# A change to a kernel

A Trainium2 kernel in raw Bass. Each change is traced through the code before it is run; then its result is given, and at the end why.

## The inputs

From the reference program:

~~~python
D_MODEL = 1024
BATCH = 1
SEQ = 512
DEPTH = 1
DEC_BATCH = 8
DEC_SEQ = 8
PAST_LEN = 4096
PAGE_SIZE = 128
N_META = 16
D_LRU = 1024
LRU_BLOCKS = 16
LRU_BW = D_LRU // LRU_BLOCKS
LRU_CONV = 4
LRU_C = 8.0
ML_HEADS = 4
D_ML = 1024
ML_DH = D_ML // ML_HEADS
MLSTM_CHUNK = 64
D_FF = 2816
FFN_CONV = 3
N_IN = D_LRU + 4 * D_ML + 2 * ML_HEADS + 2 * D_MODEL
EPS = 1e-6
kernel_name = "hawk_mlstm_parallel_gated_convffn_step"
~~~

The reference program's inputs, by name, type and shape:

~~~text
x_prompt: float32 [1, 512, 1024]
x_sample: float32 [8, 8, 1024]
state_lru_conv: float32 [1, 8, 3, 1024]
state_lru_h: float32 [1, 8, 1024]
state_mlstm_C: float32 [1, 8, 4, 256, 256]
state_mlstm_n: float32 [1, 8, 4, 256]
state_mlstm_m: float32 [1, 8, 4]
state_ffn_conv: float32 [1, 8, 2, 5632]
meta_tokens: float32 [16, 1024]
norm1_g: float32 [1, 1024]
w_in: float32 [1, 1024, 7176]
b_in: float32 [1, 7176]
lru_conv_w: float32 [1, 4, 1024]
lru_conv_b: float32 [1, 1024]
lru_w_r: float32 [1, 16, 64, 64]
lru_b_r: float32 [1, 1024]
lru_w_i: float32 [1, 16, 64, 64]
lru_b_i: float32 [1, 1024]
lru_lambda: float32 [1, 1024]
mlstm_head_g: float32 [1, 1024]
w_branch_a: float32 [1, 1024, 1024]
w_branch_b: float32 [1, 1024, 1024]
w_out: float32 [1, 1024, 1024]
norm2_g: float32 [1, 1024]
w_up: float32 [1, 1024, 5632]
ffn_conv_w: float32 [1, 3, 5632]
ffn_conv_b: float32 [1, 5632]
w_down: float32 [1, 2816, 1024]
final_g: float32 [1024]
~~~

## The kernel

This version passes the check below. Parts that the changes do not touch are left out, as marked.

~~~python
import numpy as np
import concourse.bass as bass
from concourse import mybir
from contextlib import ExitStack
F32 = mybir.dt.float32
F32R = mybir.dt.float32r
ALU = mybir.AluOpType
ACT = mybir.ActivationFunctionType
AX = mybir.AxisListType
ds = bass.ds
D = 1024
P = 128
# ... lines 13 to 29 left out
UPT = 2 * FF // P
# ... lines 31 to 91 left out
def proj_slot(h, n):
    return TILES["proj", h, n] % 2 if h else (T_HEAD0 + n) % 2
def main_tile(g):
    if g < 16:
        return T_U + g
    return TILES["proj", 0, g - 16] if g < 24 else T_WA + g - 24
TW = TT * P
PAIR = 2 * LS
VW = DH + 1
VE = DH + 2
SPILL = (2, 6, 7)
def his(h, what, c=0):
    if c == 0:
        return 11 * h + ("values", "probs").index(what) + 1
    return 11 * h + 3 * c + ("state", "probs", "queries").index(what)
def lows(h, what, c=0):
    if c == 0:
        return 15 * h + ("values", "probs", "keys").index(what) + 1
    return 15 * h + 4 * c + ("state", "probs", "keys", "queries").index(what)
ORDER = (0, 2, 4, 6, 1, 3, 5, 7)
NKW, NZ = TT + 2, TT + NB
C_SLOTS = NB
def z_of_keys(kappa):
    h, j = divmod(kappa, NKW)
    return NZ * h + (j + 1 if j < TT else TT + 4 * (j - TT + 1))
T_WB = T_NEXT
T_OUT = T_WB + 8
T_FFN = T_OUT + 8
FC_SET = P // 18
FC = -(-UPT // FC_SET)
TB = 4 * T
SLOT = 4 * HK * P
WS = P + 16
LINE = 256
SHIFT = 192
UP0 = FW - 1
US0 = UP0 + SEQ
UG = FW - 1 + LS
UW_F = US0 + UG * NS
CV_N = SEQ + UG * NB
NPAIR = UPT // 2
QK = KT // 2
QN = QK * P
QT = (TD + 2) // 2 + 1
QS = T - QT - M0
UH_F = SEQ + UP0 - QS
GROUP, LAG, GROUPS = 4, 5, 6
RING = 7
def group_size(g):
    return min(GROUP, NPAIR - GROUP * g)
def down_at(i):
    g, step = divmod(i - LAG, GROUP)
    return (g, 2 * step) if 0 <= g < GROUPS - 2 and i < NPAIR else None
def weight_order():
# ... lines 146 to 161 stand in the diff
    yield "T4", NPAIR - 1
    yield "D", g0, 1
    yield "D", g0, 2
    for m in range(3):
        yield "D", g1, m
    for m in range(3, 8):
        yield "D", g0, m
        yield "D", g1, m
PIECES = tuple(weight_order())
UNIT = {key: n for n, key in enumerate(PIECES)}
DOWN = tuple(key for key in PIECES if key[0] == "D")
DOWN_AT = {key: n for n, key in enumerate(DOWN)}
QUARTER = {"B11": 0, "B21": 1, "T1": 2, "B22": 3, "T3": 4}
X_FIRST = {"B11": 1, "T3": 2}
X_LATER = {"B21": 1, "T1": 2, "T2": 3, "T4": 4, "B22": 5}
def x_count(op, k):
    return 2 * k + X_FIRST[op] if op in X_FIRST else 2 * QK + 5 * k + X_LATER[op]
FINAL = 8 * (GROUPS - 2)
PE_ONCE = {name: n + 1 for n, name in enumerate(("rms_turned", "gate_psum", "gate_summed", "lc_done", "gt_done", "n_turned", "ssum_done", "fc_done"))}
ACT_ONCE = {name: n + 1 for n, name in enumerate(("rms_copied", "lam_exp", "gate_copied", "gate_evicted", "gate_exp", "lc_ready", "guard_ready", "n_ready", "frms", "fc_evicted"))}
def pair_in(i):
# ... lines 183 to 189 stand in the diff
    return SPLIT_AT[key]
def unit_done(*key):
    return T_FFN + UNIT[key] + 1
def down_out_count(n):
    return T_FFN + n
# ... lines 195 to 207 stand in the diff
    yield "T2", 0
    yield "T4", 0
    for i in range(NPAIR + 1):
        if 0 < i < NPAIR:
            yield "T4", i
        if i + 1 < NPAIR:
            yield "T3", i + 1
        if i + 1 < NPAIR:
            yield "T1", i + 1
        if i + 1 < NPAIR:
            yield "T2", i + 1
def copy_order():
    for i in range(NPAIR + 1):
        if i < NPAIR:
            yield "P1", i
        if i < NPAIR:
            yield "P5", i
        if i < NPAIR:
            yield "P2", i
def tap_order():
    for i in range(NPAIR + 1):
        if i:
            yield "gate", i - 1
        if i:
            yield "value", i - 1
def numbered(keys):
    return {key: n + 1 for n, key in enumerate(keys)}
ADDED = numbered(key for key in sum_order() if key[0] != "C21")
SCALED = numbered(sum_order())
READY = numbered(key for key in sum_order() if key[0] in ("C21", "C22"))
WEIGHT_SUM = numbered(weight_sum_order())
COPIED = numbered(copy_order())
TAPPED = numbered(tap_order())
class Chain:
    def __init__(self, eng, sem):
        self.eng, self.sem, self.base, self.n = eng, sem, 0, 0
    def __call__(self, ins):
        ins.then_inc(self.sem, 1)
        self.n += 1
        return ins
    def wait(self):
        self.eng.wait_ge(self.sem, self.base + self.n)
    def link(self, ins):
        self(ins)
        self.wait()
    def loop(self, first, last, per, body):
        start = self.n
        with self.eng.Fori(first, last) as i:
            self.base = start + per * (i - first)
            self.n = 0
            body(i)
            assert self.n == per, (self.n, per)
        self.base, self.n = 0, start + per * (last - first)
def grouped(ap, g):
# ... lines 262 to 269 left out
def hybrid_layer(nc, a, o):
    w_in, b_in = a["w_in"][0], a["b_in"][0]
    ctx = ExitStack()
    with ctx:
# ... lines 274 to 390 left out
        s_one, s_two, s_five = sb("sum_one", [P, QT], r), sb("sum_two", [P, QT], r + 1184), sb("part_five", [P, QT], r + 2 * 1184)
# ... lines 392 to 394 left out
        later_sum = {op: sb(f"weight_sum_{op}", [P, QN], r + 4 * QN * n) for n, op in enumerate(("T2", "T4"))}
# ... lines 396 to 398 left out
        x_ops = ("B11", "T3", "B21", "T1", "T2", "T4", "B22")
# ... lines 400 to 416 left out
        def piece(key):
            if key[0] == "D":
                return dst[DOWN_AT[key] % 2][:, 0:P * group_size(key[1])]
            if key[0] in ("T2", "T4"):
                return later_sum[key[0]][:, :] if key[1] else fst[0][:, ("T2", "T4").index(key[0])]
# ... lines 422 to 501 left out
        def acc(i, op):
            return {"B21": acc_b, "T1": acc_c, "B22": acc_c}[op] if op in ("B21", "T1", "B22") else acc_a[i % 2]
# ... lines 504 to 513 left out
        piece_split_dve = sem("piece_split_dve")
        pair_loaded = [sem("pair_loaded0"), sem("pair_loaded1")]
        w_hi, w_lo, piece_rounded, piece_split = sem("w_hi"), sem("w_lo"), sem("piece_rounded"), sem("piece_split")
# ... lines 517 to 554 left out
        d_loaded, t_done, part_copied = [sem("d_loaded0"), sem("d_loaded1")], sem("t_done"), sem("part_copied")
        sum_added, sum_scaled, val_conv, hist_done = sem("sum_added"), sem("sum_scaled"), sem("val_conv"), sem("hist_done")
        up_ready, tap_done = sem("up_ready"), sem("tap_done")
# ... lines 558 to 575 left out
        def _(sp):
# ... lines 577 to 775 left out
                        for j in range(2):
                            store_blocks(j, kdram, k_stored, 4 * (h + 1))
                c_load(h, 6)
                c_load(h, 7)
                next_load(h, 0)
                if h + 1 < HEADS:
                    load_tokens(h + 1, kt[(h + 1) % 2][:, :, :], kdram, k_stored, kt_in[(h + 1) % 2])
                    sp.wait_ge(vt_in[h % 2], moved(h))
                    for j in range(2):
                        store_blocks(j, vdram, v_stored, 4 * (h + 1) + 2)
                sp.wait_ge(z_evicted, NZ * h + TT)
                sp.dma_start(o["p_mlstm_C"][0, 0, h].rearrange("(i p) v -> p i v", p=P), cp[h % 2][:, :, 0:DH]
                             ).then_inc(cp_out, 16)
                if h + 1 == HEADS:
                    sp.wait_ge(x_spill, 48)
                    sp.dma_start(merged[:, SPILL[0]:SPILL[2], M0:], mdram).then_inc(x_spill, 16)
                for idx in range(4):
                    c_store(h, idx)
                next_load(h, 1)
                if h + 1 < HEADS:
                    load_tokens(h + 1, vt[(h + 1) % 2][:, :, 0:DH], vdram, v_stored, vt_in[(h + 1) % 2])
                if h + 1 < HEADS:
                    for idx in range(4):
                        c_load(h + 1, idx)
                for idx in range(4, 8):
                    c_store(h, idx)
                if h + 2 < HEADS:
                    c_load(h + 1, 4)
                    c_load(h + 1, 5)
                    spread_load(h + 2)
            for j in (2, 3):
                sp.wait_ge(w_lo, B_WB + j - 1)
                load(B_WB + j, (B_WB + j) % 2, wb, slice(P * j, P * j + P))
            sp.wait_ge(head_done, 2 * HEADS)
            sp.wait_ge(cp_out, 16 * HEADS)
            for n in range(C_SLOTS):
                sp.wait_ge(c_out[n], 16 * HEADS)
            sp.wait_ge(hb_lo, 8)
            sp.wait_ge(x_spill, 16)
            sp.wait_ge(rms_out, 16)
            sp.dma_start(flat(resid[:, :, :]), xdram).then_inc(x2_in, 16)
            for i in range(2, 4):
                for j in range(2):
                    b = B_WB + 2 * i + j
                    sp.wait_ge(w_lo, b - 1)
                    load(b, (B_WB + j) % 2, wb, slice(256 * i + 128 * j, 256 * i + 128 * j + P))
                if i == 2:
                    sp.dma_start(rrow[:, :], rdram.rearrange("(o t) -> o t", o=1)[:, 0:T].to_broadcast([P, T])
                                 ).then_inc(x2_in, 16)
            sp.wait_ge(act_once, ACT_ONCE["n_ready"])
            sp.dma_start(o["p_mlstm_n"].rearrange("l b h (i p) -> (l b h i) p", p=P), n_rows[0:8, :]).then_inc(n_out, 16)
            sp.dma_start(o["s_mlstm_n"].rearrange("l b h (i p) -> (l b h i) p", p=P), n_rows[8:72, :]).then_inc(n_out, 16)
            w_up, w_down = a["w_up"][0], a["w_down"][0]
            def load_pair(i):
# ... lines 830 to 838 stand in the diff
            def load_down(g, m):
                n = DOWN_AT["D", g, m]
                if n >= 2:
                    sp.wait_ge(piece_split, split_done(*DOWN[n - 2]))
                sp.dma_start(dst[n % 2][:, 0:P * group_size(g)].rearrange("p (k m) -> p k m", m=P),
                             w_down.rearrange("(k p) m -> p k m", p=P)[:, GROUP * g:GROUP * g + group_size(g), P * m:P * m + P]
                             ).then_inc(d_loaded[n % 2], 16)
            for f in range(8):
                if f == 4:
                    sp.wait_ge(m_done, 8)
                    load_pair(0)
                b = B_OUT + f
                sp.wait_ge(w_lo, b - 1)
                load(b, b % 2, a["w_out"][0], slice(P * f, P * f + P))
            sp.wait_ge(sq_added, 8)
            sp.wait_ge(x2_lo, x_count("B22", QK - 1))
            load_pair(1)
            for i in range(1, NPAIR):
                d = down_at(i + 1)
                if d:
                    load_down(*d)
                if i + 1 < NPAIR:
                    load_pair(i + 1)
                if d:
                    load_down(d[0], d[1] + 1)
            sp.wait_ge(n_out, 32)
            for key in DOWN[FINAL:]:
                load_down(key[1], key[2])
            def fc_store(j):
                def blocks(rows_):
                    c = rows_.rearrange("r (ft c) -> r ft c", c=P)
                    return c[:, j:UPT:FC_SET]
                n, r0 = len(range(j, UPT, FC_SET)), 18 * j
                sp.dma_start(blocks(o["p_ffn_conv"][0, 0]), fout[r0:r0 + 2, 0:n]).then_inc(f_out, 16)
                sp.dma_start(blocks(o["s_ffn_conv"][0].rearrange("b j c -> (b j) c")), fout[r0 + 2:r0 + 18, 0:n]
                             ).then_inc(f_out, 16)
            def store_feature(m):
                sp.wait_ge(y_turned, m + 1)
                for a_ in range(4):
                    d0 = P * m + 32 * a_
                    sp.dma_start(ydram.rearrange("(b t) d -> t b d", t=32)[:, :, d0:d0 + 32],
                                 y_blocks[m % 3][32 * a_:32 * a_ + 32, :].rearrange("p (b f) -> p b f", f=32)
                                 ).then_inc(y_stored[m % 3], 16)
            for m in range(4):
                store_feature(m)
            sp.wait_ge(act_once, ACT_ONCE["fc_evicted"])
            for m in range(4, 6):
                store_feature(m)
            for n in range(3):
                sp.wait_ge(y_stored[n], 16 * 4 * 2)
            sp.dma_start(y[:, 0:TT - 1, 0:6 * P], ydram[0:SEQ, 0:6 * P].rearrange("(i p) d -> p i d", p=P)
                         ).then_inc(y_in, 16)
            sp.dma_start(y[0:TD - SEQ, TT - 1, 0:6 * P], ydram[SEQ:TD, 0:6 * P]).then_inc(y_in, 16)
            for j in range(FC_SET):
# ... lines 893 to 905 left out
        def _(pool):
# ... lines 907 to 971 left out
            for n, key in enumerate(PIECES):
                if key[0] in SPLIT_BY_DVE:
                    continue
                pool.wait_ge(piece_rounded, rounded(*key))
                pool.tensor_tensor(in_blocks(flo[n % RING], key), packed(piece(key)),
                                   in_blocks(fhi[n % RING], key).bitcast(F32), ALU.subtract).then_inc(piece_split, 1)
        @block.scalar
        def _(act):
# ... lines 980 to 1295 left out
            def ahead(*key):
                if UNIT[key] + RING < len(PIECES):
                    piece_hi(UNIT[key] + RING)
# ... lines 1299 to 1303 left out
            for f in range(8):
# ... lines 1305 to 1309 left out
                if f < QK:
                    x_high("B11", k_, one, f)
                    act.activation(xsum[:, k_], two, ACT.Copy, scale=gain(f))
                    act.wait_ge(x2_sum, f + 1)
                    x_high("T3", k_, xdiff[:, :], f)
                else:
                    n = QK + 3 * k_
                    x_high("B21", k_, one, f)
                    act.wait_ge(x2_sum, n + 1)
                    x_high("T1", k_, xsum[:, k_])
                    act.wait_ge(x2_sum, n + 2)
                    x_high("T2", k_, xdiff[:, :])
                    x_high("T4", k_, two, f)
                    act.wait_ge(x2_sum, n + 3)
                    x_high("B22", k_, xfour[:, :])
                if f:
                    act.wait_ge(sq_added, f)
                act.activation(xsq[:, :], resid[:, f, M0:], ACT.Square).then_inc(xsq_done, 1)
                if f == 4:
                    piece_hi(0)
                    piece_hi(1)
                elif f == 6:
                    piece_hi(2)
                    piece_hi(3)
            act.wait_ge(tile_done, T_OUT + 8)
            act.wait_ge(w_lo, B_FFN)
            for n in range(4, RING):
                if n == 5:
                    act.wait_ge(pe_once, PE_ONCE["ssum_done"])
                    act.activation(rbc[:, :], of(wide[1], M0), ACT.Sqrt, scale=1.0 / D, bias=eps).then_inc(act_once, 1)
                piece_hi(n)
            hist = cols[:, C_FC:C_FC + P * NB].rearrange("p (b c) -> p b c", c=P)
            def history(i, j):
                ft = i + UPT // 2 * j
                if i:
                    act.wait_ge(gate_conv if j else val_conv, i)
                act.activation(grouped(up[:, j, US0:UW_F - UG], UG)[:, :, 0:FW - 1], hist[:, :, ft:ft + UPT + 1:UPT], ACT.Copy
                               ).then_inc(hist_done, 1)
            def part_one(i):
                act.wait_ge(tile_done, unit_done("B11", i))
                if i:
                    act.wait_ge(sum_added, ADDED["C11", i - 1])
                act.activation(s_one[:, 0:QS], acc(i, "B11")[:, 0:QS], ACT.Copy).then_inc(part_copied, 1)
            def part_five(i):
                act.wait_ge(tile_done, unit_done("T1", i))
                if i:
                    act.wait_ge(sum_added, ADDED["C22", i - 1])
                act.activation(s_five[:, :], acc(i, "T1"), ACT.Copy).then_inc(part_copied, 1)
            def part_two(i):
                act.wait_ge(tile_done, unit_done("T2", i))
                if i:
                    act.wait_ge(sum_added, ADDED["C12", i - 1])
                act.activation(s_two[:, 0:QS], acc(i, "T2")[:, 0:QS], ACT.Copy).then_inc(part_copied, 1)
# ... lines 1363 to 1368 stand in the diff
                act.activation(cv[j], up[:, j, 0:CV_N], ACT.Identity,
                               scale=cols[:, C_FCW[0] + ft:C_FCW[0] + ft + 1], bias=cols[:, C_FCB + ft:C_FCB + ft + 1]
                               ).then_inc(tap_done, 1)
            def gelu(i):
                act.wait_ge(gate_conv, i + 1)
                act.activation(cv[1], cv[1], ACT.Gelu_apprx_tanh).then_inc(gelu_done, 1)
            def product_hi(i):
                g, k_ = divmod(i, GROUP)
                act.wait_ge(prod_done, i + 1)
                if g >= 2:
                    act.wait_ge(tile_done, unit_done("D", g - 2, 7))
                act.activation(gh[g % 2][:, k_, 0:SEQ], cv[1][:, 0:SEQ], ACT.Copy).then_inc(g_hi, 1)
                act.activation(gh[g % 2][:, k_, SEQ:], sample_product, ACT.Copy).then_inc(g_hi, 1)
            history(0, 0)
            history(0, 1)
            for i in range(NPAIR):
                d = down_at(i)
                part_one(i)
# ... lines 1387 to 1410 stand in the diff
                    history(i, 1)
            def square(m):
                act.wait_ge(tile_evicted, down_out_count(FINAL + m + 1))
                if m >= 3:
                    act.wait_ge(fin_acc, m - 2)
                act.activation((facc if m == 0 else fsq[1 + m % 2])[:, META:T], resid[:, m, META:], ACT.Square
                               ).then_inc(fin_sq, 1)
                act.wait_ge(fin_sq, m + 1)
                act.activation(resid[:, m, META:], resid[:, m, META:], ACT.Copy,
                               scale=cols[:, C_FG + m:C_FG + m + 1]).then_inc(fin_gain, 1)
            i, g0, g1 = NPAIR - 1, GROUPS - 2, GROUPS - 1
            first_tap(i, 1)
            ahead("D", g0, 0)
            gelu(i)
            ahead("T4", i)
            first_tap(i, 0)
            ahead("D", g0, 1)
            ahead("D", g0, 2)
            product_hi(i)
            ahead("D", g1, 0)
            ahead("D", g1, 1)
            square(0)
            ahead("D", g1, 2)
            square(1)
            ahead("D", g0, 3)
            square(2)
            ahead("D", g1, 3)
            ahead("D", g0, 4)
            square(3)
            full = UPT // FC_SET
            rest = 18 * (UPT - FC_SET * full)
            act.wait_ge(pe_once, PE_ONCE["fc_done"])
            st(act.activation(flat(fout[:, 0:full]), bank2(0)[0:18 * FC_SET, 0:P * full], ACT.Copy))
            st.wait()
            act.activation(fout[0:rest, full], bank2(0)[0:rest, P * full:P * full + P], ACT.Copy
                           ).then_inc(act_once, 1)
            for m in range(4, 7):
                square(m)
            act.activation(misc[:, 205:206], eps, ACT.Sqrt)
            act.wait_ge(fin_acc, 5)
            for n, (t0, t1) in enumerate(((META, CUT), (CUT, T))):
                act.wait_ge(fin_first, n + 1)
                act.activation(fsq[2][:, t0:t1], resid[:, 7, t0:t1], ACT.Square).then_inc(fin_sq, 1)
            def root(n):
                i0, i1 = (0, 2) if n == 0 else (2, TT)
                act.wait_ge(fin_sum, n + 1)
                act.activation(rmsf[:, i0:i1], fsum[n], ACT.Sqrt, scale=1.0 / D, bias=eps).then_inc(fin_root, 1)
            root(0)
            for i in range(TT):
                n = P if i < TT - 1 else TD - SEQ
                if i == 2:
                    root(1)
                act.wait_ge(fin_rms, 1 if i < 2 else 2)
# ... lines 1464 to 1466 left out
        def _(dve):
# ... lines 1468 to 1936 left out
            def weight_sum_two(i):
                w = fst[i % 2]
                dve.wait_ge(t_done, WEIGHT_SUM["T1", i])
                if i == 0:
                    dve.wait_ge(piece_split, split_done("B11", 0))
                elif i == 1:
                    dve.wait_ge(tile_done, T_OUT + 8)
                else:
                    dve.wait_ge(piece_split, split_done("T2", i - 1))
                tt(piece(("T2", i)), w[:, 2], w[:, 3], ALU.subtract).then_inc(t_done, 1)
            def weight_sum_four(i):
                dve.wait_ge(t_done, WEIGHT_SUM["T2", i])
                if i == 0:
                    dve.wait_ge(piece_split, split_done("B21", 0))
                elif i > 1:
                    dve.wait_ge(piece_split, split_done("T4", i - 1))
                tt(piece(("T4", i)), fst[i % 2][:, 1], piece(("T2", i)), ALU.add).then_inc(t_done, 1)
# ... lines 1954 to 1964 left out
            for f in range(8):
# ... lines 1966 to 1971 left out
                if f < QK:
                    tt(xdiff[:, :], one, two, ALU.subtract).then_inc(x2_sum, 1)
                    x_low("B11", k_, one, f)
                    x_low("T3", k_, xdiff[:, :], f)
                else:
                    n = QK + 3 * k_
                    dve.wait_ge(x2_hi, x_count("T3", k_))
# ... lines 1979 to 1983 left out
                    x_low("B21", k_, one, f)
                    x_low("T1", k_, xsum[:, k_])
                    x_low("T2", k_, xdiff[:, :])
                    x_low("T4", k_, two, f)
                    dve.wait_ge(x2_sum, n + 3)
                    x_low("B22", k_, xfour[:, :])
# ... lines 1990 to 2011 left out
            def weight_low(*key):
                n = UNIT[key]
                dve.wait_ge(piece_rounded, rounded(*key))
                tt(in_blocks(flo[n % RING], key), packed(piece(key)), in_blocks(fhi[n % RING], key).bitcast(F32), ALU.subtract
                   ).then_inc(piece_split_dve, 1)
# ... lines 2017 to 2022 left out
            def sum_one_one(i):
                b = acc(i, "B21")[:, 0:QS]
                dve.wait_ge(part_copied, COPIED["P1", i])
                dve.wait_ge(tile_done, unit_done("B21", i))
                tt(b, s_one[:, 0:QS], b, ALU.add).then_inc(sum_added, 1)
                dve.wait_ge(sum_added, ADDED["C11", i])
                if i:
                    dve.wait_ge(val_conv, i)
                tt(up[:, 0, 0:QS], b, rbc[:, 0:QS], ALU.mult).then_inc(sum_scaled, 1)
            def sum_one_two(i):
                c = acc(i, "B22")[:, 0:QS]
                dve.wait_ge(part_copied, COPIED["P2", i])
                dve.wait_ge(tile_done, unit_done("B22", i))
                tt(c, s_two[:, 0:QS], c, ALU.add).then_inc(sum_added, 1)
                dve.wait_ge(sum_added, ADDED["C12", i])
                if i:
                    dve.wait_ge(gate_conv, i)
                tt(up[:, 1, 0:QS], c, rbc[:, 0:QS], ALU.mult).then_inc(sum_scaled, 1)
            def second_half(i, j, z):
                st(tt(up[:, j, QS:US0], z[:, 0:UH_F], rtwo[:, 0:UH_F], ALU.mult))
                ins = tt(sample_rows(up[:, j])[:, :, FW - 1:], grouped(z[:, UH_F:QT], LS), grouped(rtwo[:, UH_F:QT], LS),
                         ALU.mult)
                ins.then_inc(sum_scaled, 1)
                dve.wait_ge(sum_scaled, SCALED["C22" if j else "C21", i])
                last_rows(i, j)
            def sum_two_two(i):
                b = acc(i, "B21")
                dve.wait_ge(part_copied, COPIED["P5", i])
                dve.wait_ge(tile_done, unit_done("T3", i))
                dve.wait_ge(sum_scaled, SCALED["C11", i])
                tt(b, s_five[:, :], acc(i, "T3"), ALU.add).then_inc(sum_added, 1)
                dve.wait_ge(sum_added, ADDED["C22", i])
                second_half(i, 1, b)
            def two_one(i):
                dve.wait_ge(tile_done, unit_done("T4", i))
                second_half(i, 0, acc(i, "T4"))
            def other_taps(i, j):
                ft, U, c_ = i + UPT // 2 * j, up[:, j], cv[j]
                w = [cols[:, C_FCW[m] + ft:C_FCW[m] + ft + 1] for m in range(FW)]
                dve.wait_ge(tap_done, TAPPED["gate" if j else "value", i])
                st.link(mul_add(c_, U[:, 1:1 + CV_N], w[1], c_))
                mul_add(c_, U[:, 2:2 + CV_N], w[2], c_).then_inc(gate_conv if j else val_conv, 1)
            def sample_conv(c_):
                return bass.AP(c_.tensor, c_.offset + US0, [c_.ap[0], [UG, NB], [1, LS]])
            def product(i):
                dve.wait_ge(gelu_done, i + 1)
                dve.wait_ge(val_conv, i + 1)
                st(tt(grouped(sample_product, LS), sample_conv(val_taps[:, :]), sample_conv(cv[1]), ALU.mult))
                st.wait()
                tt(cv[1][:, 0:SEQ], cv[0][:, 0:SEQ], cv[1][:, 0:SEQ], ALU.mult).then_inc(prod_done, 1)
            def product_lo(i):
                g, k_ = divmod(i, GROUP)
                dve.wait_ge(g_hi, 2 * i + 1)
                st(tt(gl[g % 2][:, k_, 0:SEQ], cv[1][:, 0:SEQ], gh[g % 2][:, k_, 0:SEQ].bitcast(F32), ALU.subtract))
                st.wait()
                dve.wait_ge(g_hi, 2 * i + 2)
                tt(gl[g % 2][:, k_, SEQ:], sample_product, gh[g % 2][:, k_, SEQ:].bitcast(F32), ALU.subtract).then_inc(g_lo, 1)
            def down_evict(g, m):
                dve.wait_ge(tile_done, unit_done("D", g, m))
                tt(resid[:, m, META:], of_down(down_out(g, m), META), resid[:, m, META:], ALU.add).then_inc(tile_evicted, 1)
            st.wait()
# ... lines 2084 to 2114 stand in the diff
            product(i - 1)
            product_lo(i - 1)
            for m in range(7):
                down_evict(GROUPS - 1, m)
                if m == 0:
                    for b_ in (facc, fsq[2], f7):
                        st(dve.memset(b_[:, 0:META], 0.0))
                        st(dve.memset(b_[:, T:FIN], 0.0))
                    st.wait()
                if m >= 2:
                    accumulate(m - 1)
                if m < 6:
                    dve.wait_ge(fin_gain, m + 1)
                    if m > 2:
                        dve.wait_ge(y_stored[m % 3], 16 * 4)
                    dve.transpose(y_blocks[m % 3][:, :], resid[:, m, META:]).then_inc(y_turned, 1)
            z = down_out(GROUPS - 1, 7)
            accumulate(6)
            dve.wait_ge(tile_done, unit_done("D", GROUPS - 1, 7))
            for t0, t1 in ((META, CUT), (CUT, T)):
                tt(resid[:, 7, t0:t1], of_down(z, t0, t1), resid[:, 7, t0:t1], ALU.add).then_inc(fin_first, 1)
            for n, (t0, t1) in enumerate(((META, CUT), (CUT, T))):
                dve.wait_ge(fin_first, n + 1)
                ts(f7[:, t0:t1], resid[:, 7, t0:t1], cols[:, C_FG + 7:C_FG + 8], None, ALU.mult).then_inc(fin_last, 1)
            dve.wait_ge(fin_sq, 9)
            dve.wait_ge(fin_acc, 6)
            tt(facc[:, CUT:T], facc[:, CUT:T], fsq[2][:, CUT:T], ALU.add).then_inc(fin_acc, 1)
            def inverse(n):
                i0, i1 = (0, 2) if n == 0 else (2, TT)
                dve.wait_ge(fin_root, n + 1)
                dve.reciprocal(rmsf[:, i0:i1], rmsf[:, i0:i1]).then_inc(fin_rms, 1)
            inverse(0)
            dve.wait_ge(y_in, 32)
            for i in range(TT):
                n = P if i < TT - 1 else TD - SEQ
                if i == 2:
                    inverse(1)
                dve.wait_ge(fin_rms, 1 if i < 2 else 2)
                ts(y[0:n, i, 0:6 * P], y[0:n, i, 0:6 * P], rmsf[0:n, i:i + 1], None, ALU.mult).then_inc(y_dve, 1)
        @block.tensor
        def _(pe):
            def begin(t):
                if not isinstance(t, int) or t >= 2:
                    pe.wait_ge(tile_evicted, t - 1)
            def split_product(z, slot, kn, xh_, xl_, wait_k=None, ks=None, weight=None, m0=0):
                wh, wl = weight or (whi[:, slot], wlo[:, slot])
                for kk in ks or range(kn):
                    if wait_k:
                        wait_k(kk)
                    for m, (w, x) in enumerate(((wh, xh_), (wh, xl_), (wl, xh_))):
                        for t0, t1 in halves(m0):
                            x_ = x[:, kk, t0:t1] if t0 else early(x, kk, t1)
                            last = pe.matmul(of(z, t0 or -2, t1), w[:, kk * WS:kk * WS + P], x_,
                                             start=kk == 0 and m == 0, stop=kk == kn - 1 and m == 2)
# ... lines 2169 to 2468 left out
                    mix(11)
                score(0)
                fill(h + 1, 0)
                for c in range(TT):
                    values(c)
                    if c < 4:
                        score(c + 1)
                        fill(h + 1, c + 1)
            for f in range(2):
                gemm(B_WB + f, T_WB + f, (B_WB + f) % 2, (T_WB + f) % 2, KT, xh, xl,
                     None if f else lambda kk: pe.wait_ge(hb_lo, kk + 1))
            pe.wait_ge(z_evicted, NZ * HEADS)
            pe.wait_ge(y_evicted, 5 * HEADS)
            pe.transpose(by[0:72, 0:P], nst[:, :, :].rearrange("p b n -> p (b n)"), ident[:, :]).then_inc(pe_once, 1)
            for f in range(2, 8):
                t = T_WB + f
                gemm(B_WB + f, t, (B_WB + f) % 2, t % 2, KT, xh, xl)
                if f == 4:
                    pe.wait_ge(act_once, ACT_ONCE["n_ready"])
            for f in range(8):
                gemm(B_OUT + f, T_OUT + f, (B_OUT + f) % 2, (T_OUT + f) % 2, KT, mh, ml,
                     None if f else lambda kk: pe.wait_ge(m_lo, kk + 1))
            def up_product(op, i, first):
                n, z = UNIT[op, i], acc(i, op)
                w, l = fhi[n % RING], flo[n % RING]
                pe.wait_ge(piece_split_dve if op in SPLIT_BY_DVE else piece_split, split_done(op, i))
                for kk in range(QK):
                    if i == 0:
                        pe.wait_ge(x2_lo, x_count(op, kk))
                    for m, (w_, x_) in enumerate(((w, fxh[op]), (w, fxl[op]), (l, fxh[op]))):
                        last = pe.matmul(z[:, 0:QT], w_[:, kk * WS:kk * WS + P], x_[:, kk], start=first and kk == 0 and m == 0,
                                         stop=kk == QK - 1 and m == 2, skip_group_check=True)
                last.then_inc(tile_done, 1)
            def down_product(g, m):
                n, z, kn = UNIT["D", g, m], down_out(g, m), group_size(g)
                w, l = fhi[n % RING], flo[n % RING]
                pe.wait_ge(piece_split, split_done("D", g, m))
                first, last_ = g < GROUPS - 1, g != GROUPS - 2
                for kk in range(kn):
                    pe.wait_ge(g_lo, GROUP * g + kk + 1)
                    for o_, (w_, x_) in enumerate(((w, gh[g % 2]), (w, gl[g % 2]), (l, gh[g % 2]))):
                        for t0, t1 in ((META, HALF_D), (HALF_D, T)):
                            last = pe.matmul(of_down(z, t0, t1), w_[:, kk * WS:kk * WS + P], x_[:, kk, t0 - META:t1 - META],
                                             start=first and kk == 0 and o_ == 0, stop=last_ and kk == kn - 1 and o_ == 2,
                                             skip_group_check=True)
                last.then_inc(tile_done, 1)
            for i in range(NPAIR):
                d = down_at(i)
                if i >= 2:
                    pe.wait_ge(sum_scaled, SCALED["C21", i - 2])
                up_product("B11", i, True)
                if i == 0:
                    pe.wait_ge(sq_added, 8)
# ... lines 2522 to 2536 stand in the diff
                    pe.wait_ge(tile_evicted, T_OUT + 8)
                up_product("T1", i, True)
                if i:
                    pe.wait_ge(sum_scaled, SCALED["C11", i - 1])
                    pe.wait_ge(sum_scaled, SCALED["C22", i - 1])
                else:
                    pe.wait_ge(tile_evicted, T_OUT + 8)
# ... lines 2544 to 2554 stand in the diff
            pe.wait_ge(tile_evicted, down_out_count(FINAL))
            down_product(g0, 0)
            pe.wait_ge(sum_added, ADDED["C22", i])
            up_product("T4", i, False)
            for block_ in ("C11", "C12", "C22"):
                pe.wait_ge(sum_scaled, SCALED[block_, i])
            down_product(g0, 1)
            pe.wait_ge(sum_scaled, SCALED["C21", i])
            down_product(g0, 2)
            for m in range(3):
                down_product(g1, m)
            for m in range(3, 8):
                pe.wait_ge(tile_evicted, down_out_count(FINAL + (1, 2, 3, 5, 4)[m - 3]))
                down_product(g0, m)
                down_product(g1, m)
                if m == 3:
                    pe.wait_ge(tile_evicted, down_out_count(FINAL + 3))
                    for n in range(FC):
                        ft, w_ = FC_SET * n, 18 * min(FC_SET, UPT - FC_SET * n)
                        last = pe.transpose(bank2(0)[0:w_, P * n:P * n + P],
                                            flast[:, ft:ft + w_ // 18].rearrange("p f r -> p (f r)"), ident[:, :])
                    last.then_inc(pe_once, 1)
            def sums(buf, tiles, start=True, stop=True):
                for i in tiles:
                    z = fsum[0][:, i:i + 1] if i < 2 else fsum[1][:, i - 2:i - 1]
                    last = pe.matmul(z, buf[:, META + P * i:META + P * i + P], ones[:, 0:1], start=start and i in (0, 2),
                                     stop=stop, skip_group_check=True)
                return last
            def turn_out(i, f):
                n = P if i < TT - 1 else TD - SEQ
                t0 = META + P * i
                x_ = f7[:, t0:t0 + n] if f == 7 else resid[:, f, t0:t0 + n]
                return pe.transpose(final(i)[0:n, P * (f - 6):P * (f - 5)], x_, ident[:, :])
            pe.wait_ge(fin_acc, 6)
            pe.wait_ge(tile_evicted, down_out_count(FINAL + 7))
            sums(facc, range(2), stop=False)
            pe.wait_ge(fin_gain, 7)
            pe.wait_ge(act_once, ACT_ONCE["fc_evicted"])
            for i in range(4):
                turn_out(i, 6)
            pe.wait_ge(fin_sq, 8)
            sums(fsq[2], range(2), start=False).then_inc(fin_sum, 1)
            pe.wait_ge(fin_last, 1)
            turn_out(0, 7).then_inc(fin_turned, 1)
            turn_out(1, 7).then_inc(fin_turned, 1)
            pe.wait_ge(fin_acc, 7)
            sums(facc, range(2, TT)).then_inc(fin_sum, 1)
            pe.wait_ge(fin_first, 2)
            pe.wait_ge(fin_last, 2)
            turn_out(2, 7).then_inc(fin_turned, 1)
            turn_out(3, 7).then_inc(fin_turned, 1)
            turn_out(4, 6)
            turn_out(4, 7).then_inc(fin_turned, 1)
# ... lines 2608 to 2630 left out
~~~

## The check

Each version is built for the chip and then run in the instruction-level simulator with its race detector on. The run must end, and the outputs must be finite and agree with the reference within bounds. A version can fail by a data race, a semaphore race, a deadlock, NaN or inf, wrong values, a read of memory that it has not written, or a refusal by the build. The simulator fills memory that was never written with NaN and refuses most reads of bytes that still belong to an earlier tile.

## Change 1, to the kernel above

~~~diff
--- before.py
+++ after.py
@@ -146,16 +146,16 @@
     for i in range(NPAIR):
         d = down_at(i)
         yield "B11", i
+        if i:
+            yield "T4", i - 1
         if d:
             yield "D", *d
-        if i:
-            yield "T4", i - 1
         yield "T1", i
         yield "B21", i
         yield "T2", i
-        yield "B22", i
         if d:
             yield "D", d[0], d[1] + 1
+        yield "B22", i
         yield "T3", i
     g0, g1 = GROUPS - 2, GROUPS - 1
     yield "D", g0, 0
@@ -183,7 +183,7 @@
     return 32 * (i // 2 + 1)
 def rounded(*key):
     return UNIT[key] + 1
-SPLIT_BY_DVE = ("B22", "T3",)
+SPLIT_BY_DVE = ()
 SPLIT_AT = {key: n + 1 for n, key in enumerate(key for key in PIECES if key[0] not in SPLIT_BY_DVE)}
 SPLIT_AT.update({key: n + 1 for n, key in enumerate(key for key in PIECES if key[0] in SPLIT_BY_DVE)})
 def split_done(*key):
@@ -195,13 +195,13 @@
 def sum_order():
     for i in range(NPAIR + 1):
         if i:
-            yield "C22", i - 1
-        if i:
             yield "C21", i - 1
         if i < NPAIR:
+            yield "C11", i
+        if i < NPAIR:
+            yield "C22", i
+        if i < NPAIR:
             yield "C12", i
-        if i < NPAIR:
-            yield "C11", i
 def weight_sum_order():
     yield "T3", 0
     yield "T1", 0
@@ -830,9 +830,8 @@
                 if i >= 2:
                     if i == 2:
                         sp.wait_ge(piece_split, split_done("T4", 0))
-                    sp.wait_ge(piece_split, split_done("B21", i - 2))
+                    sp.wait_ge(piece_split, split_done("T3", i - 2))
                     sp.wait_ge(t_done, WEIGHT_SUM["T4", i - 2])
-                    sp.wait_ge(piece_split_dve, split_done("T3", i - 2))
                 for q0, c0 in ((0, P * i), (2, FF + P * i)):
                     sp.dma_start(fst[i % 2][:, q0:q0 + 2].rearrange("p q (k m) -> p (q k) m", m=P),
                                  w_up.rearrange("(k p) m -> p k m", p=P)[:, :, c0:c0 + P]).then_inc(pair_loaded[i % 2], 16)
@@ -1363,6 +1362,7 @@
             def first_tap(i, j):
                 ft = i + UPT // 2 * j
                 act.wait_ge(up_ready, READY["C22" if j else "C21", i])
+                act.wait_ge(sum_scaled, SCALED["C12" if j else "C11", i])
                 act.wait_ge(hist_done, 2 * i + 2)
                 if i:
                     act.wait_ge(g_lo if j else prod_done, i)
@@ -1387,24 +1387,22 @@
                 if i:
                     first_tap(i - 1, 1)
                 ahead("B11", i)
+                part_five(i)
                 if i:
+                    ahead("T4", i - 1)
+                    first_tap(i - 1, 0)
                     gelu(i - 1)
+                part_two(i)
                 if d:
                     ahead("D", *d)
-                if i:
-                    ahead("T4", i - 1)
-                part_five(i)
-                if i:
-                    first_tap(i - 1, 0)
-                part_two(i)
                 ahead("T1", i)
                 ahead("B21", i)
                 ahead("T2", i)
                 if i:
                     product_hi(i - 1)
-                ahead("B22", i)
                 if d:
                     ahead("D", d[0], d[1] + 1)
+                ahead("B22", i)
                 ahead("T3", i)
                 if i:
                     history(i, 0)
@@ -2084,31 +2082,27 @@
             for i in range(NPAIR):
                 d = down_at(i)
                 if i:
-                    sum_two_two(i - 1)
+                    other_taps(i - 1, 1)
                     weight_sum_four(i)
-                weight_low("B22", i)
-                if i:
-                    other_taps(i - 1, 1)
                 if i + 1 < NPAIR:
                     weight_sums(i + 1)
-                weight_low("T3", i)
+                if i:
+                    two_one(i - 1)
                 if d:
                     down_evict(*d)
-                if i:
-                    two_one(i - 1)
                 if i + 1 < NPAIR:
                     weight_sum_two(i + 1)
                 if i:
                     other_taps(i - 1, 0)
                     product(i - 1)
-                sum_one_two(i)
+                sum_one_one(i)
                 if i:
                     product_lo(i - 1)
                 if d:
                     down_evict(d[0], d[1] + 1)
-                sum_one_one(i)
+                sum_two_two(i)
+                sum_one_two(i)
             i = NPAIR
-            sum_two_two(i - 1)
             other_taps(i - 1, 1)
             two_one(i - 1)
             other_taps(i - 1, 0)
@@ -2522,15 +2516,15 @@
                     for t0, t1 in halves(M0):
                         last = pe.matmul(of(wide[1], t0, t1), ones[:, :], rbc[:, t0 - M0:t1 - M0], start=True, stop=True)
                     last.then_inc(pe_once, 1)
+                if i:
+                    pe.wait_ge(sum_added, ADDED["C22", i - 1])
+                    up_product("T4", i - 1, False)
                 if d:
                     if d == (0, 0):
                         pe.wait_ge(act_once, ACT_ONCE["frms"])
                     else:
                         pe.wait_ge(tile_evicted, down_out_count(8 * d[0] + d[1]))
                     down_product(*d)
-                if i:
-                    pe.wait_ge(sum_added, ADDED["C22", i - 1])
-                    up_product("T4", i - 1, False)
                 if i:
                     pe.wait_ge(sum_scaled, SCALED["C12", i - 1])
                 else:
@@ -2544,11 +2538,11 @@
                 up_product("B21", i, True)
                 pe.wait_ge(part_copied, COPIED["P1", i])
                 up_product("T2", i, False)
-                pe.wait_ge(part_copied, COPIED["P5", i])
-                up_product("B22", i, False)
                 if d:
                     pe.wait_ge(tile_evicted, down_out_count(8 * d[0] + d[1] + 1))
                     down_product(d[0], d[1] + 1)
+                pe.wait_ge(part_copied, COPIED["P5", i])
+                up_product("B22", i, False)
                 pe.wait_ge(part_copied, COPIED["P2", i])
                 up_product("T3", i, False)
             i, g0, g1 = NPAIR - 1, GROUPS - 2, GROUPS - 1
~~~

### Trace

1. Hunks in order.
 - weight_order: T4(i-1) moves before the first D; the second D moves before B22. This sets UNIT, the ring slot `n % RING` and tile_done counts.
 - SPLIT_BY_DVE becomes empty: B22 and T3 splits go to Pool, on piece_split.
 - sum_order per trip is now C21(i-1), C11(i), C22(i), C12(i).
 - load_pair waits on split T3(i-2) in place of B21, and the piece_split_dve wait goes.
 - first_tap gains a sum_scaled wait.
 - ACT trip: part_five goes earlier, gelu after first_tap(i-1,0), ahead B22 after the second D.
 - DVE trip: sum_two_two(i) moves into its own trip, both weight_low calls go, sum_one_one precedes sum_one_two, and the tail loses sum_two_two.
 - PE: T4(i-1) before D; the second D before B22, whose P5 wait travels with it.

2. Do the numberings still match issue order? UPT = 2·2816/128 = 44, so NPAIR = 22. down_at is set for trips 5 to 20 (g 0 to 3, since g < 4); trip 21 gives g = 4 and None. Pieces per trip with D: B11, T4(i-1), D, T1, B21, T2, D', B22, T3. PE issues exactly that order, and ACT's ahead calls follow it too. The tail is D g0 0, T4 21, D g0 1, and so on, which agrees on both engines.

3. Sum counters. DVE trip 0: C11, C22, C12. Trip 1: two_one(0) = C21(0), then C11(1), C22(1), C12(1). After the loop: C21(21). That equals sum_order, so SCALED is right. ADDED drops C21: C11, C22, C12, which matches the sum_added increments. READY runs C22(0), C21(0), C22(1), the order of second_half calls. copy_order P1, P5, P2 equals ACT's part_one, part_five, part_two. weight_sum_order (T4 i, T3 and T1 i+1, T2 i+1) equals weight_sum_four, weight_sums, weight_sum_two.

4. Pool now splits everything. SPLIT_AT enumerates all PIECES and Pool's `continue` never fires. PE picks `piece_split_dve if op in SPLIT_BY_DVE else piece_split`, hence piece_split. Only Pool raises it in the printed lines. The added Pool work is the same SBUF fp32 `tensor_tensor` already used for B11; the Trainium skill's GPSIMD page bars only PSUM there, and these operands are not PSUM.

5. Is reuse of fst safe in load_pair? Quarters: B11 0, B21 1, T1 2, B22 3, T3 4. T3 is the last fst piece of a pair in piece order, and reaching its count needs every earlier split. T2 and T4 read w[1], w[2], w[3]; the T4 sum wait `WEIGHT_SUM["T4", i - 2]` covers these. T4(0) itself lives in fst[0], is unit 7, after T3(0) at unit 5; the kept `split_done("T4", 0)` wait at i == 2 covers it. ACT's rounding reads precede the Pool split through piece_rounded. The dropped waits are implied.

6. PSUM banks. T1 and B22 share acc_c: T1(i) starts after SCALED C12(i-1), and B22(i), accumulating, waits on `COPIED["P5", i]`, so part_five has read T1 first. B21 uses acc_b: it waits on C11(i-1) and C22(i-1); sum_two_two writes acc_b only after `SCALED["C11", i]`, so C11 has read B21. acc_a[i%2] runs B11, T2 after P1, T3 after P2, T4 after ADDED C22. sum_two_two reads T3 and adds to C22 before T4 accumulates. B11(i+2) waits on C21(i). Since T4(i-1) and B11(i) lie in different parities, their new adjacency conflicts nowhere.

7. Does sum_two_two(i) overwrite up[:, 1, QS:] while trip i-1's taps still read it? It has no gate_conv wait of its own; only sum_one_two has one, and that now comes later. But in the same DVE trip product(i-1) does `dve.wait_ge(gelu_done, i + 1)` with argument i-1, and gelu(i-1) on ACT waits on gate_conv i, raised by other_taps(i-1,1). other_taps itself waited on first_tap. So the write follows by semaphore. For j = 0, two_one(i-1) follows product(i-2), which waited on val_conv; sum_one_one has its own val_conv wait.

8. Does first_tap(i,1) read up[:, 1, 0:QS] before C12(i)? up_ready for C22 now comes earlier than C12, which would be a race. The added `SCALED["C12" if j else "C11", i]` closes exactly this. C12(i) ends DVE trip i, and ACT first_tap(i,1) stands in trip i+1, so no cycle. history rows are the first FW-1 of each sample group, while second_half writes from FW-1 on: disjoint.

9. cv and the products. With gelu after first_tap(i-1,0), gelu touches cv[1] and the tap cv[0]. The tap waits on prod_done i-1, raised in trip i-1. first_tap(i-1,1) waits on g_lo i-1, from product_lo(i-2) in DVE trip i-1.

10. Deadlock, trip 0 and 1. Units 0–6 (B11, T1, B21, T2, B22, T3, B11_1) are converted before the loop, the last by `range(4, RING)`. PE runs trip 0 with P1, P5, P2 supplied as tiles finish. DVE trip 0: weight_sums(1), weight_sum_two(1), C11, C22, C12. In trip 1 ACT part_one(1) needs B11(1), then first_tap(0,1) needs C12(0): done. DVE other_taps(0,1), weight_sum_four(1). PE T4(0) needs ADDED C22(0): done in trip 0, where formerly it came in trip 1.

11. Middle trip, i = 10. ACT: part_one, first_tap(9,1), ahead B11 (piece B22(10)), part_five after T1, ahead T4(9) (piece T3(10), summed in trip 9), first_tap(9,0) after two_one(9), which needs only PE T4(9). gelu(9) needs other_taps(9,1), already issued. part_two needs T2(10), converted in trip 9 (7 units earlier is B22(9)). ahead D gives B11(11); ahead T1 gives T4(10), whose sum is early in DVE trip 10; ahead T2 gives T1(11), after weight_sums(11). ahead B22 gives T2(11), after weight_sum_two(11), which sits before product on DVE. PE D' waits for the eviction of D, which DVE does after two_one, not depending on D'. DVE evicts D' before sum_two_two; PE issues D' before B22 and T3, so neither waits on the other in reverse. The old order with D' after B22 would equally be served.

12. SP. load_pair(i+1) needs T3(i-1) split, converted by ahead T4(i-2) in trip i-1 for a nine-unit trip, or a trip earlier for seven; and the T4(i-1) sum, early in DVE trip i-1. The load_down calls in front need splits of D in trip i, converted in trip i-1. weight_sums(i+1) in DVE trip i can therefore proceed.

13. Products: D in trip i = 4g+5+step needs g_lo 4g+4, from product_lo(4g+3) in DVE trip 4g+4 at the latest. Eviction counts keep their order.

14. Tail. Trip 20's ahead T3 gives T3(21); trip 21's ahead T4(20) gives T4(21), after weight_sum_four(21). PE's T4(21) waits on C22(21), done inside the loop, and the C11, C12, C22 loop is satisfied before C21. The DVE tail's missing sum_two_two has already run once for 21.

15. The bodies of piece_hi, weight_sums, last_rows and down_out are left out, so any wait there is not judged. On the printed lines every count and reuse closes. The riskiest new access is C22's early write into up[:, 1, QS:], closed by product's gelu_done wait, next to the first_tap read of C12's half, closed by the added sum_scaled wait. The forecast is a pass.

Verdict before the run: it passes the check (chance of passing: 86 in 100).

### Result

The version passed the check. It also gave the right result on a Trainium2 chip.

## Why change 1 passed

A near version failed with a data race:

~~~text
RaceCondition: Single-core race (core 0)
WRITE(up_156) without proper synchronization with prior op READ(up_156) which is Activation instruction #452, but this WRITE is only synchronized with Activation instructions through #445.
Prior Instruction I-2630 : ACT Activation wait:S[hist_done]>=2 out=[dt.float32@bank_set:[[2048, 128], [1, 592]]] in=[dt.float32@up_156_set+604:[[1208, 128], [1, 592]], dt.float32@cols_190_set+342:[[1920, 128], [1, 1]], dt.float32@cols_190_set+406:[[1920, 128], [1, 1]], 0] func=ActivationFunctionType.Identity  update:S[tap_done]++1
[cut]
~~~

From that version to this one:

~~~diff
--- before.py
+++ after.py
@@ -1363,4 +1363,5 @@
                 ft = i + UPT // 2 * j
                 act.wait_ge(up_ready, READY["C22" if j else "C21", i])
+                act.wait_ge(sum_scaled, SCALED["C12" if j else "C11", i])
                 act.wait_ge(hist_done, 2 * i + 2)
                 if i:
~~~

The change moves `C22` from the start of the next trip to a place before `C12` in its own trip: `sum_order` now yields `C21`, `C11`, `C22`, `C12`. `first_tap(i, 1)` reads `up[:, 1, 0:CV_N]`. The up_ready wait names `READY["C22"]`, which formerly came after `C12` and now precedes its write of `up[:, 1, 0:QS]`. The line that restores the order is `act.wait_ge(sum_scaled, SCALED["C12" if j else "C11", i])`.

The near version lacks only that line. Its message names an Activation read of `up` at offset 604, half of the 1208-element row, with `hist_done` >= 2: the tap with i = 0, j = 1. The WRITE is likely `sum_one_two(0)`. At i = 0 it skips the gate_conv wait, and its `COPIED["P2", i]` wait covers ACT only through part_two(0), which fits "#445" against the tap's #452.

With the wait, the read follows the write. For j = 0, `C21` already follows `C11`, so the wait adds no new order there.

The rule, from the message: a read and a write of the same bytes on two engines need a semaphore order. In the other direction, the early `C22` write is ordered by product's `gelu_done` wait.

The trace in hindsight. The forecast was right. Step 8 decided it: it asked whether the gate tap could read before `C12`, and closed that with the added sum_scaled wait, the very line the near version lacks. Step 7 closed the opposite direction for `up`; step 9 looked at the reuse of `cv`. 

Step 15 left the unprinted bodies of piece_hi, weight_sums, last_rows and down_out unjudged, and step 10 relied on conversions done there; the pass settles that no hang or race arose from them in the simulator, and the chip run separately gave the right result.

To carry over. When partial results that together fill one buffer are reordered, check that the reader's wait still names the last of them to be written; a ready count raised by what was formerly the last writer no longer covers the others.
